# A change to a kernel

A Trainium2 kernel in Tile for eight cores. Each change is traced through the code before it is run; then its result is given, and at the end why.

## The inputs

From the reference program:

~~~python
D_MODEL = 1024
BATCH = 1
SEQ = 256
DEPTH = 2
GRID_W = 64
CTX_LEN = 256
HEAD_DIM = 64
ATTN_WIDTH = D_MODEL // 2
N_HEADS = ATTN_WIDTH // HEAD_DIM
N_KV_HEADS = N_HEADS // 4
GQA_GROUP = N_HEADS // N_KV_HEADS
KV_WIDTH = N_KV_HEADS * HEAD_DIM
ROPE_PAIRS = HEAD_DIM // 4
ROPE_THETA = 10000.0
Q_BLOCK = 128
ATTN_SCALE = HEAD_DIM ** -0.5
LRU_WIDTH = D_MODEL // 4
LRU_BLOCKS = 4
LRU_BLOCK = LRU_WIDTH // LRU_BLOCKS
LRU_CONV_W = 4
LRU_PAD = (2, 1)
LRU_C = 8.0
SC_WIDTH = D_MODEL // 4
SC_CONV_W = 3
SC_PAD = (1, 1)
MIX_WIDTH = ATTN_WIDTH + LRU_WIDTH + SC_WIDTH
IN_WIDTH = ATTN_WIDTH + 2 * KV_WIDTH + 2 * LRU_WIDTH + 3 * SC_WIDTH
D_FF = (8 * D_MODEL // 3 + 127) // 128 * 128
N_MOD = 9
EPS = 1e-6
kernel_name = 'hymba_style_diffusion_hybrid_block'
~~~

The reference program's inputs, by name, type and shape, before any split over the cores:

~~~text
x: bfloat16 [1, 256, 1024]
c: bfloat16 [1, 1024]
ctx: bfloat16 [1, 256, 1024]
c_ctx: bfloat16 [1024]
w_mod: bfloat16 [2, 1024, 9216]
b_mod: bfloat16 [2, 9216]
norm_g: bfloat16 [2, 3, 1024]
w_ffn_in: bfloat16 [2, 2, 1024, 5632]
w_ffn_out: bfloat16 [2, 2, 2816, 1024]
w_in: bfloat16 [2, 1024, 2048]
q_norm_g: bfloat16 [2, 64]
k_norm_g: bfloat16 [2, 64]
lru_conv_w: bfloat16 [2, 4, 256]
lru_conv_b: bfloat16 [2, 256]
lru_wa: bfloat16 [2, 2, 4, 64, 64]
lru_ba: bfloat16 [2, 2, 256]
lru_wx: bfloat16 [2, 2, 4, 64, 64]
lru_bx: bfloat16 [2, 2, 256]
lru_lambda: bfloat16 [2, 2, 256]
sc_conv_w: bfloat16 [2, 3, 256]
sc_conv_b: bfloat16 [2, 256]
grp_norm_g: bfloat16 [2, 1024]
w_out: bfloat16 [2, 1024, 1024]
final_norm_g: bfloat16 [1024]
~~~

## The kernel

This version passes the check below. Parts that the changes do not touch are left out, as marked.

~~~python
import math
import ml_dtypes
import numpy as np
from concourse import mybir
import concourse.bass as bass
from concourse.kernels.custom_comms.mesh import tile_mesh_einops_device
AF = mybir.ActivationFunctionType
OP = mybir.AluOpType
AX = mybir.AxisListType
BF = mybir.dt.bfloat16
F32 = mybir.dt.float32
F16 = mybir.dt.float16
G8 = [list(range(8))]
ALL = ("core_a", "core_b", "hbm")
CL = 44.0
N = 256
HN = 128
DFF = 352
CH = ((0, 128), (128, 128), (256, 96))
TW = 131
MAGIC = 1597463007.0
def input_shard_spec():
    return {
        "w_ffn_out": (None, None, ALL, None),
        "w_out": (None, None, ALL),
    }
# ... lines 27 to 53 left out
def kernel(tc, ins, outs):
# ... lines 55 to 65 left out
    SILU, EXP = "silu_and_others", "natural_log_exp_and_others"
    def load_table(name):
        if table[0] != name:
            nc.scalar.preload_act_table_set(name)
            table[0] = name
    def act(out, in_, func, **kw):
        need = {AF.Exp: "natural_log_exp_and_others", AF.Ln: "natural_log_exp_and_others", AF.Silu: "silu_and_others"}.get(func)
        if need:
            load_table(need)
        i = nc.scalar.activation(out, in_, func, **kw)
        last[0] = i
        return i
    V = nc.vector
    last = [None]
    def mm(*a, **k):
        last[0] = nc.tensor.matmul(*a, **k)
        return last[0]
    ET = mybir.EngineType
    I32 = mybir.dt.int32
    with tc.sbuf_pool(name="w", bufs=1) as wp, tc.sbuf_pool(name="c", bufs=1) as cp, \
# ... lines 86 to 94 left out
        PA = cp.tile([40, 128], BF, name="PA")
        wmA = wp.tile([128, 8, 256], BF, name="wm256")
# ... lines 97 to 100 left out
        bc = cp.tile([128, 392], BF, name="bc")
# ... lines 102 to 104 left out
        xin = [sp.tile([128, 2, 1024], BF, name=f"rx{h}") for h in range(2)]
        xsrc = [ins[nm][0].rearrange("(a p) n -> p a n", p=128) for nm in ("ctx", "x")]
        e(out=xin[0][:], in_=xsrc[0])
        win, wout, wmx, wmo, wmd = {}, {}, {}, {}, {}
# ... lines 109 to 115 left out
        def later(cost, out, in_):
            queue.append((cost, out, in_, key[0]))
# ... lines 118 to 121 left out
        def used(*k):
            uses[k] = uses.get(k, 0) + 1
        def closed(k):
            g = gates.get(k)
            return g is not None and uses.get(g, 0) < (1 if g[0] == "mod" else 2)
        def ensure(k):
            while any(q[3] == k for q in queue):
                issue(next(i for i, q in enumerate(queue) if q[3] == k))
            return arr[k]
        def issue(j):
            cost, o, i_, k = queue.pop(j)
            credit[0] -= cost
            dma[0] = max(dma[0], now[0]) + cost
            arr.setdefault(k, Ev())
            if not any(q[3] == k for q in queue):
                arr[k].t = dma[0] + 2.0
            i = e(out=o, in_=i_)
            if last[0] is not None and now[0] > 0:
                tc.add_manual_dep(i.ins, last[0].ins.name,
                                  mybir.DependencyInfo(mybir.DependencyClass.Sync, mybir.DependencyReason.DATA),
                                  reason="pace")
        def pump(us):
            credit[0] += us
            while credit[0] > 0:
                j = next((j for j, q in enumerate(queue) if not closed(q[3])), None)
                if j is None:
                    credit[0] = 0.0
                    break
                issue(j)
        def load_win(l, f):
            key[0] = ("win", l, f)
            a = wp.tile([128, 8, 704], BF, name="win", bufs=2)
            v = ins["w_ffn_in"][l, f].rearrange("(k p) n -> p k n", p=128)
            for q in range(4):
                ks = slice(q * 2, q * 2 + 2)
                for g in range(2):
                    later(0.55, a[:, ks, g * DFF:(g + 1) * DFF], v[:, ks, bass.ds(pid * DFF + 2816 * g, DFF)])
            win[l, f] = a
        def load_wout(l, f):
            key[0] = ("wou", l, f)
            b = wp.tile([128, 3, 1024], BF, name="wou", bufs=2)
            o = ins["w_ffn_out"][l, f]
            later(0.75, b[:, 0, :], o[0:128])
            later(0.75, b[:, 1, :], o[128:256])
            later(0.6, b[0:96, 2, :], o[256:352])
            wout[l, f] = b
        def load_mod(l, m0, m1, bufs):
            key[0] = ("mod", l, m0)
            n = (m1 - m0) * 128
            t = wp.tile([128, 8, n], BF, name=f"wm{n}", bufs=bufs)
            step = 4 if n < 700 else 2
            for q in range(0, 8, step):
                later(0.36 * n * step / 512, t[:, q:q + step, :], wmv[l][:, q:q + step, bass.ds(1024 * m0 + pid * n, n)])
            wmd[l, m0] = t
        def load_mix(l):
            key[0] = ("mix", l)
            a = wp.tile([128, 8, 384], BF, name=f"wmx{l}")
            b = wp.tile([128, 8, 128], BF, name=f"wmo{l}")
# ... lines 180 to 190 left out
        PR = cp.tile([26, 2, 128], BF, name="PR")
        V.memset(PR[:], 0.0)
        PM = cp.tile([26, 128], BF, name="PM")
        V.memset(PM[:], 0.0)
        do = bass.ds(pid * 128, 128)
        fc = cp.tile([128, 640], F32, name="fc")
        gwt = cp.tile([128, 2, 2, 64], BF, name="gw")
        gw = [gwt[:, :, l] for l in range(2)]
        ocol = bass.ds(odd * 32, 32)
        def p(k, out, in_):
            key[0] = k
            later(0.4, out, in_)
        def params():
# ... lines 204 to 207 left out
            g(out=PM[2:10, 32:64], in_=cw[:, other])
            g(out=PM[10:12, 0:96].rearrange("p (a c) -> p a c", a=3), in_=cwb[:, own].unsqueeze(1).broadcast_to([2, 3, 32]))
            g(out=PM[10:12, 96:128], in_=cwb[:, other])
            g(out=PM[12:14, 64:128].rearrange("p (d c) -> p d c", d=2), in_=ins["lru_ba"][:, :, own])
# ... lines 212 to 224 left out
        load_win(0, 0)
        key[0] = "x1"
        later(1.6, xin[1][:], xsrc[1])
        load_mod(0, 2, 5, 1)
        p("pr", PR[13:22], ins["b_mod"].rearrange("l (m e) -> m l e", m=9)[:, :, do])
        p("pr", PR[22:25], ins["norm_g"].rearrange("l n e -> n l e")[:, :, do])
        p("pr", PR[25:26, 0], ins["final_norm_g"].unsqueeze(0)[:, do])
        load_wout(0, 0)
        key[0] = "par"
# ... lines 234 to 252 left out
        gsel = bc[:, 256:260]
        oneb = bc[:, 260:261]
        idh = cp.tile([128, 128], F16, name="idh")
        sfill = cp.tile([128, N], F16, name="sfill")
        id0 = cp.tile([128, 128], F32, name="id0")
        eps = cp.tile([128, 1], F32, name="eps")
        one = cp.tile([128, 1], F32, name="one")
        cl = cp.tile([128, 1], F32, name="cl")
        PC = cp.tile([128, 2, 26], F32, name="PC")
        PX = cp.tile([128, 2, 13], F32, name="PX")
        PCA = cp.tile([128, 40], F32, name="PCA")
        rbt = [[cp.tile([128, 258], F32, name=f"rb{h}{i}") for i in range(2)] for h in range(2)]
        rbi = [0, 0]
        def small(shape, dt=F32):
            return pS_.tile(shape, dt, name="s")
        PE, ACT, DVE, POOL = "PE", "ACT", "DVE", "POOL"
        class Task:
            def __init__(self, gen, t, pri):
                self.gen, self.ready, self.pri, self.done = gen, t, pri, Ev()
                self.req = None
# ... lines 273 to 275 left out
        slots = {"a": [0.0] * 3, "o": [0.0] * 3, "s": [0.0] * 2}
        def put(tag):
            slots[tag].append(cur[0].ready)
        def spawn(gen):
            t = Task(gen, cur[0].ready if cur[0] else now[0], cur[0].pri if cur[0] else 0)
            tasks.append(t)
            return t.done
        def advance(t):
            cur[0] = t
            try:
                t.req = next(t.gen)
            except StopIteration:
                t.done.t = t.ready
                tasks.remove(t)
        DYN = True
        LA, LB = 0.2, 0.9
# ... lines 292 to 351 left out
        def rsqrt(src, n, scale, tag, half=True):
            v = sp.tile([128, n], F32, name=f"nv{tag}")
            y = sp.tile([128, n], F32, name=f"ny{tag}")
            a = sp.tile([128, n], F32, name=f"na{tag}")
            y16 = sp.tile([128, n], F16, name=f"nz{tag}")
            yield DVE, 0.07
            V.tensor_scalar(v[:], src, 0.5 * scale, 0.5e-6, OP.mult, OP.add)
            yield DVE, 0.07
            V.tensor_scalar(y[:].bitcast(I32), v[:].bitcast(I32), -0.5, MAGIC - 4194304.0, OP.mult, OP.add)
            for it in range(2):
                if n == 2:
# ... lines 363 to 370 left out
                yield DVE, 0.07
                o = y if it == 0 or not half else y16
                V.scalar_tensor_tensor(o[:], a[:], 1.5, y[:], OP.subtract, OP.mult)
            return y16 if half else y
        def bcast_rows(h, y, out):
            yield "s"
            yield PE, 0.13, 0.25
            ps = small([128, N])
            for t in range(2):
                mm(ps[:, t * 128:(t + 1) * 128], y[:, t:t + 1].to_broadcast([128, 128]), idh[:], start=True, stop=True)
            rb = rbt[h][rbi[h] % 2]
            rbi[h] += 1
            yield ACT, 0.26
            act(rb[:, 0:N], ps[:], AF.Copy)
            put("s")
            out.append(rb)
        xr = [None, None]
        gpr, gate, shs = {}, {}, {}
        def mod_mm(w, nt):
            ps = pS_.tile([128, 72, 2], F32, name="s")
            for j in range(nt):
                for k in range(8):
                    mm(ps[:, j, :], w[:, k, j * 128:(j + 1) * 128], c2[:, k, :], start=(k == 0), stop=(k == 7))
            return ps
        def mod_ag(ps, nt, tag):
            sb = sp.tile([128, nt * 2], F32, name=f"ms{tag}")
            V.tensor_copy(sb[:], ps[:, 0:nt, :].rearrange("p t v -> p (t v)"))
            G = sp.tile([128, 8, nt * 2], F32, name=f"mg{tag}")
            tile_mesh_einops_device(tc, G[:], sb[:], repeat="R p f -> S p R f", replica_groups=G8, stream=2)
            return G
        for l in range(2):
            gpr[l] = cp.tile([128, 3, 2], F32, name=f"gpr{l}")
            gate[l] = cp.tile([128, 3, 2], F32, name=f"gate{l}")
            shs[l] = cp.tile([128, 3, 2, 2], F16, name=f"shs{l}")
        def mod_fin(l, G, m0, m1):
            k = m1 - m0
            md = sp.tile([128, k, 2], F32, name=f"md{m0}")
            gv = G[:].rearrange("p r f -> p (r f)").rearrange("p (m r v) -> p m r v", r=8, v=2)
            yield DVE, 0.07
            V.tensor_copy(md[:].unsqueeze(2), gv[:, :, bass.ds(pid, 1), :])
            yield DVE, 0.07
            V.tensor_tensor(md[:], md[:], PC[:, l, 13 + m0:13 + m1].unsqueeze(2).broadcast_to([128, k, 2]), OP.add)
            for m in range(m0, m1):
                n = m // 3
                yield DVE, 0.07, 0.2
                if m % 3 == 0:
                    V.tensor_copy(shs[l][:, n, :, 0], md[:, m - m0])
                elif m % 3 == 1:
                    V.tensor_scalar(gpr[l][:, n], md[:, m - m0], 1.0, PC[:, l, 22 + n:23 + n], OP.add, OP.mult)
                else:
                    V.tensor_scalar(gate[l][:, n], md[:, m - m0], 1.0 if n == 1 else 0.5, None, OP.mult)
        Tb = [None, None]
        def norm_send(h, gcol, sh):
            S = sp.tile([128, TW], F32, name=f"S{h}", bufs=2)
            sq = sp.tile([128, N], BF, name=f"sq{h}")
            yield ACT, 0.31, 0.0
            act(sq[:], xr[h][:], AF.Square)
            yield DVE, 0.33, 0.5
            V.tensor_scalar(S[:, 0:HN].bitcast(F16), xr[h][:], gcol, None, OP.mult)
            if sh is None:
                V.memset(S[:, HN:HN + 1], 0.0)
            else:
                V.tensor_copy(S[:, HN:HN + 1].bitcast(F16), sh)
            yield "s"
            yield PE, 0.1, 0.3
            ps = small([128, 2])
            for t in range(2):
                mm(ps[:, t:t + 1], sq[:, t * 128:(t + 1) * 128], oneb, start=True, stop=True)
            yield DVE, 0.07
            V.tensor_copy(S[:, HN + 1:TW], ps[:])
            put("s")
            T = sp.tile([128, 8, TW], F32, name=f"T{h}", bufs=2)
            if sh is None:
                stop[0] = False
                spawn(filler(9))
            yield POOL, 0.1, 2.5
            tile_mesh_einops_device(tc, T[:], S[:], repeat="R p f -> S p R f", replica_groups=G8, stream=h)
            Tb[h] = T
        def ssum(h, T):
            ss = sp.tile([128, 2], F32, name=f"ssum{h}")
            yield DVE, 0.09
            V.tensor_reduce(ss[:], T[:, :, HN + 1:TW].rearrange("p r t -> p t r"), AX.X, OP.add)
            return ss
        def rb_newton(h, T, out):
            ss = yield from ssum(h, T)
            y = yield from rsqrt(ss[:], 2, 1.0 / 1024, h)
            yield from bcast_rows(h, y, out)
        def rs_table(ss, n, scale, tag):
            lg = sp.tile([128, n], F32, name=f"lg{tag}")
            y = sp.tile([128, n], F16, name=f"yt{tag}")
            yield ACT, 0.1, 0.25
            act(lg[:], ss, AF.Ln, scale=scale, bias=eps[:])
            yield ACT, 0.1, 0.25
            act(y[:], lg[:], AF.Exp, scale=-0.5)
            return y
        def rb_table(h, T, out, after):
            ss = yield from ssum(h, T)
            yield after
            y = yield from rs_table(ss[:], 2, 1.0 / 1024, h)
            yield from bcast_rows(h, y, out)
        rx = [None, None]
        def rhs(T, k):
            if T.dtype == F16:
                return T[:, k, 0:N + 2]
            return T[:, k, 0:HN + 1].bitcast(F16)
        sev = {}
        def to_table(name, after):
            yield after
            yield ACT, 1.3
            load_table(name)
        NOW = Ev()
        NOW.t = 0.0
        def stage(n):
            cur[0].pri = n
        def ffn(l, f, h, rbgen=None, after=None, tail=False):
            sev.setdefault((l, f, h), Ev())
            yield ensure(("win", l, f))
            W = win[l, f]
            T = Tb[h]
            if tail:
                stop[0] = True
            hid = sp.tile([128, 3, N], F16, name=f"hid{h}")
            rbl = []
            rbe = spawn(rbgen(rbl) if rbgen else rb_newton(h, T, rbl))
            z, sg, evs = {}, {}, []
            tags = {}
            pools = {"a": pa, "o": pO, "s": pS_}
            otags = ["a"] * 3 if tail else ["o"] * 3
            def imm(c, g, ps, k0):
                o, m = CH[c]
                for k in range(k0, k0 + 4):
                    mm(ps[0:m], W[:, k, g * DFF + o:g * DFF + o + m], rhs(T, k), start=(k == 0), stop=(k == 7))
            def ev(c, g, ps):
                m = CH[c][1]
                yield rbe
                yield DVE, 0.34
                rb = rbl[0]
                zz = sp.tile([128, 258], F32, name=f"z{g}{h}", bufs=2)
                V.tensor_tensor(zz[0:m], ps[0:m], rb[0:m], OP.mult)
                put(tags[2 * c + g])
                z[c, g] = zz
            def fin(c):
# ... lines 513 to 518 left out
                sg[c] = sp.tile([128, N], F32, name=f"sg{h}", bufs=2)
# ... lines 520 to 524 left out
                yield DVE, 0.4
                V.scalar_tensor_tensor(hid[0:m, c], zz[0:m, 0:N], zz[0:m, N:N + 1], sg[c][0:m], OP.add, OP.mult)
            fins = []
            for c in range(3):
                for g in range(2):
# ... lines 530 to 534 left out
                    ps = pools[tags[i]].tile([128, 258], F32, name=tags[i])
                    for k0 in (0, 4):
                        yield PE, 0.53, 0.53 + k0 * 0.03
                        imm(c, g, ps, k0)
                    evs.append(spawn(ev(c, g, ps)))
                fins.append(spawn(fin(c)))
            used("imm", l, f)
            yield ensure(("wou", l, f))
            WO = wout[l, f]
            pt = sp.tile([128, 8, N], F16, name=f"pt{h}")
            bank = {}
            def omm(j, cs):
                if j not in bank:
                    bank[j] = pools[otags[j]].tile([128, 2, N], F32, name=otags[j])
                for q in range(2):
                    dd = (2 * j + q) * 128
                    for c in cs:
                        o, m = CH[c]
                        mm(bank[j][:, q, :], WO[0:m, c, dd:dd + 128], hid[0:m, c],
                                     start=(c == 0 and q == 0), stop=(c == 2 and q == 1))
            def oev(j):
                if j % 2 == 0:
                    yield ACT, 0.48
                    act(pt[:, 2 * j:2 * j + 2, :], bank[j][:], AF.Copy)
                else:
                    yield DVE, 0.6
                    V.tensor_copy(pt[:, 2 * j:2 * j + 2, :], bank[j][:])
                put(otags[j])
            yield fins[0]
            yield fins[1]
            yield otags[0] + "3"
            for j in range(3):
                yield PE, 0.53, 0.53
                omm(j, (0, 1))
            yield fins[2]
            oe = []
            for j in range(3):
                yield PE, 0.27, 0.27
                omm(j, (2,))
                oe.append(spawn(oev(j)))
            yield "?oas"
            otags.append(cur[0].choice)
            for cs in ((0, 1), (2,)):
                yield PE, 0.27 * len(cs), 0.27 * len(cs)
                omm(3, cs)
            oe.append(spawn(oev(3)))
            used("omm", l, f)
            for v in oe:
                yield v
            yield POOL, 0.1, 2.5
            rx[h] = sp.tile([128, 8, N], F16, name=f"rx{h}")
            tile_mesh_einops_device(tc, rx[h][:], pt[:], rearrange="R P S F -> S P R F", replica_groups=G8, stream=h)
        stop = [False]
        def filler(cap):
            stage(50)
            yield "s"
            w = small([128, N])
            n = 0
            while not stop[0] and n < cap:
                n += 1
                yield PE, 0.45 if n < 10 else 0.23, 0.24
                for _ in range(2):
                    nc.tensor.matmul(w[:], idh[:], sfill[:], start=True, stop=True)
            put("s")
        def post(l, n, h, gcol, sh):
            yield "s"
            yield PE, 1.0, 1.15
            ps = small([128, N])
            for r in range(8):
                mm(ps[:], idh[:], rx[h][:, r, :], start=(r == 0), stop=(r == 7))
            x2 = sp.tile([128, N], F32, name=f"xr{h}", bufs=2)
            yield DVE, 0.4
            V.scalar_tensor_tensor(x2[:], ps[:], gate[l][:, n, h:h + 1], xr[h][:], OP.mult, OP.add)
            put("s")
            xr[h] = x2
            yield from norm_send(h, gcol, sh)
        mc = {}
        s8s = {}
        def mix_consts(l):
            P = PX[:, l, :]
            cd = cp.tile([64, 4, 128], BF, name=f"cd{l}")
            for j in range(4):
                yield DVE, 0.17, 0.17
                V.tensor_scalar(cd[:, j, :], cbm, P[0:64, 1 + j:2 + j], None, OP.mult)
            sd = cp.tile([128, 3, 32], BF, name=f"sd{l}")
            for j in range(3):
                yield DVE, 0.13, 0.13
                V.tensor_scalar(sd[64:96, j, :], idb[64:96, 64:96], P[64:96, 8 + j:9 + j], None, OP.mult)
            pg = cp.tile([128, 128], F16, name=f"pg{l}")
            yield DVE, 0.2, 0.2
            V.tensor_scalar(pg[:], permf, P[:, 0:1], None, OP.mult)
            cg = cp.tile([128, N], F16, name=f"cosg{l}")
            yield DVE, 0.3, 0.3
            V.tensor_scalar(cg[:], cosf, P[:, 0:1], None, OP.mult)
            gb = cp.tile([128, 1], F32, name=f"gb{l}")
            V.tensor_scalar(gb[:], P[:, 6:7], CL, None, OP.add)
            mc[l] = [cd, sd, pg, cg, gb,
                     cp.tile([64, 512], F16, name=f"kT{l}"), cp.tile([128, 4, 64], F16, name=f"v{l}")]
        def lam_consts(l):
            lam = PX[64:128, l, 7:8]
            t1 = sp.tile([128, 4], F32, name=f"lamt{l}")[64:128]
            yield ACT, 0.18, 0.2
            act(t1[:, 0:1], lam, AF.Relu, scale=-1.0)
            act(t1[:, 1:2], lam, AF.Abs)
            yield ACT, 0.09, 0.25
            act(t1[:, 2:3], t1[:, 1:2], AF.Exp, scale=-1.0)
            yield ACT, 0.09, 0.25
            act(t1[:, 3:4], t1[:, 2:3], AF.Ln, bias=1.0)
            yield DVE, 0.07
            s8 = cp.tile([128, 2], F32, name=f"s8{l}")[64:128]
            V.tensor_tensor(t1[:, 0:1], t1[:, 0:1], t1[:, 3:4], OP.add)
            yield DVE, 0.14, 0.3
            V.tensor_scalar(s8[:, 0:1], t1[:, 0:1], -8.0, None, OP.mult)
# ... lines 648 to 650 left out
        ub = [cp.tile([128, N + 3], F16, name=f"ub{h}") for h in range(2)]
        tb = [cp.tile([128, N + 2], F16, name=f"tb{h}") for h in range(2)]
# ... lines 653 to 657 left out
        def mixer(l, h, full, after, tev):
            P = PX[:, l, :]
            cd, sd, pg, cosg, gb, kT, vs = mc[l]
            T = Tb[h]
            yield ensure(("mix", l))
            WM = wmx[l]
            rbl, pin = [], {}
            def inproj(i):
                yield "a"
                ps = pa.tile([128, 258], F32, name="a")
                for k in range(8):
                    if k % 4 == 0:
                        yield PE, 0.53, 0.53 + k * 0.03
                    mm(ps[:], WM[:, k, i * 128:(i + 1) * 128], rhs(T, k), start=(k == 0), stop=(k == 7))
                pin[i] = ps
            z = [sp.tile([128, 258], F32, name=f"z{i}{h}", bufs=2 if i < 2 else 1) for i in range(3)]
            bias = [t[:, N:N + 1] for t in z]
            rbe = spawn(rb_table(h, T, rbl, after))
            uev, vev, gev, ue = Ev(), Ev(), Ev(), Ev()
            U = ub[h]
            Z = sp.tile([128, N], F16, name=f"Z{h}")
            raw = sp.tile([128, N], F32, name=f"raw{h}")
            gq = sp.tile([128, N], F32, name=f"gq{h}")
            G = gq[96:128]
            def lru():
                yield rbe
                yield DVE, 0.34
                V.tensor_tensor(z[1][:], pin[1][:], rbl[0][:], OP.mult)
                put("a")
                yield ACT, 0.4
                act(U[:, 2:N + 2], z[1][:, 0:N], AF.Identity, bias=bias[1])
# ... lines 689 to 691 left out
                pc = pO.tile([128, N], F32, name="o")
                for j in range(4):
                    mm(pc[:], cd[:, j, :], U[0:64, j:j + N], start=(j == 0), stop=(j == 3))
                uc = sp.tile([128, N], F16, name=f"uc{h}")
                yield ACT, 0.36
# ... lines 697 to 699 left out
                pgt = pO.tile([128, N], F32, name="o")
                for i in range(2):
                    mm(pgt[64 * i:64 * i + 64], gw[l][64:128, i], uc[64:128], start=True, stop=True)
                tg = sp.tile([128, N], F32, name=f"tg{h}")
                yield DVE, 0.33
                V.tensor_scalar(tg[:], pgt[:], gb[:], 0.0, OP.add, OP.max)
                put("o")
                yield ACT, 0.4
                act(tg[:], tg[:], AF.Exp, scale=-1.0, bias=cl[:])
                yield ACT, 0.31
                act(tg[:], tg[:], AF.Ln, bias=1.0)
                ii = sp.tile([64, N], F32, name=f"ii{h}")
                aa = sp.tile([64, N], F32, name=f"aa{h}")
                a2 = sp.tile([64, N], F32, name=f"a2{h}")
                xi = sp.tile([64, N], F32, name=f"xi{h}")
# ... lines 715 to 722 left out
                yield DVE, 0.4, 0.0
                V.scalar_tensor_tensor(ii[:], pc[0:64], P[0:64, 5:6], tg[0:64], OP.add, OP.mult)
                put("o")
                yield ACT, 0.31
                act(a2[:], a2[:], AF.Exp, scale=0.5)
# ... lines 728 to 731 left out
                hf = sp.tile([32, N], F32, name=f"hf{h}")
                hb = sp.tile([32, N], F32, name=f"hb{h}")
# ... lines 734 to 737 left out
                yield DVE, 0.6, 0.0
                V.tensor_tensor_scan(hf[:], aa[0:32], xi[0:32], i0, OP.mult, OP.add)
                yield DVE, 0.6
                V.tensor_tensor_scan(hb[:, ::-1], aa[32:64, ::-1], xi[32:64, ::-1], i1, OP.mult, OP.add)
                hst[l] = (hf, hb)
                lev[l, h].t = cur[0].ready
                if full:
                    hs = sp.tile([128, N], F32, name=f"hs{h}")
                    yield DVE, 0.34
                    V.tensor_tensor(hs[96:128], hf[:], hb[:], OP.add)
                    yield gev
                    yield DVE, 0.34
                    V.tensor_tensor(raw[64:96], hs[96:128], G, OP.mult)
            def attn(pe):
# ... lines 752 to 754 left out
                V.tensor_tensor(z[0][:], pin[0][:], rbl[0][:], OP.mult)
                put("a")
                sq = sp.tile([128, N], BF, name=f"sqA{h}")
                yield ACT, 0.4
                act(sq[:], z[0][:, 0:N], AF.Square, bias=bias[0])
                yield "s"
                yield PE, 0.13
                pn = small([128, N])
                mm(pn[:], blkb, sq[:], start=True, stop=True)
                rq = sp.tile([128, N], F32, name=f"rq{h}")
                yield ACT, 0.36
                act(rq[:], pn[:], AF.Ln, bias=eps[:])
                put("s")
                yield ACT, 0.31
                act(rq[:], rq[:], AF.Exp, scale=-0.5)
                zn = sp.tile([128, N], F16, name=f"zn{h}")
                yield DVE, 0.4
                V.scalar_tensor_tensor(zn[:], z[0][:, 0:N], bias[0], rq[:], OP.add, OP.mult)
                qT = sp.tile([64, N], F16, name=f"qT{h}")
                ksl = kT[:, h * N:(h + 1) * N]
# ... lines 775 to 780 left out
                else:
                    yield "s"
                    yield PE, 0.13, 0.2
                    pp = small([128, N])
                    mm(pp[:], pg[:], zn[:], start=True, stop=True)
                    t1 = sp.tile([128, N], F16, name="rt1")
                    t2 = sp.tile([128, N], F16, name="rt2")
# ... lines 788 to 790 left out
                    V.tensor_tensor(t2[:], pp[:], sinf, OP.mult)
                    put("s")
                    yield DVE, 0.2, 0.0
                    V.tensor_tensor(ksl, t1[64:128], t2[64:128], OP.add)
                    yield DVE, 0.2
                    V.tensor_tensor(qT[:], t1[0:64], t2[0:64], OP.add)
                kev[l, h].t = cur[0].ready
                if not full:
# ... lines 799 to 801 left out
                nk = 2 if h == 0 else 4
                po = [None]
                pev = Ev()
                if (l, h) == (1, 1):
                    spawn(filler(999))
                def soft(t):
                    yield "a"
                    yield PE, 0.2
                    pS = pa.tile([128, 512], F32, name="a")
                    mm(pS[:, 0:nk * 128], qT[:, t * 128:(t + 1) * 128], kT[:, 0:nk * 128], start=True, stop=True)
                    st = sp.tile([128, 4], F32, name=f"smx{h}", bufs=2)
                    yield DVE, 0.33 if h == 0 else 0.6
                    V.tensor_reduce(st[:, 1:2], pS[:, 0:nk * 128], AX.X, OP.max, negate=True)
                    pr = sp.tile([128, 512], F16, name=f"prob{h}", bufs=2)
                    yield ACT, 0.5 if h == 0 else 0.66
                    act(pr[:, 0:nk * 128], pS[:, 0:nk * 128], AF.Exp, bias=st[:, 1:2], accum_out=st[:, 2:3])
                    put("a")
                    yield DVE, 0.07
                    V.reciprocal(st[:, 3:4], st[:, 2:3])
                    dg = sp.tile([128, 128], F16, name=f"dg{h}", bufs=2)
                    yield DVE, 0.1
                    V.tensor_scalar(dg[:], idh[:], st[:, 3:4], None, OP.mult)
                    yield "a"
                    yield PE, 0.1 * nk
                    pT = pa.tile([128, 4, 128], F32, name="a")
                    for kt in range(nk):
                        mm(pT[:, kt, :], pr[:, kt * 128:(kt + 1) * 128], dg[:], start=True, stop=True)
                    PT = sp.tile([128, 4, 128], F16, name=f"PT{h}", bufs=2)
                    yield ACT, 0.27 if h == 0 else 0.48
                    act(PT[:, 0:nk], pT[:, 0:nk], AF.Copy)
                    put("a")
                    yield vev
                    if t == 0:
# ... lines 835 to 839 left out
                    if po[0] is None:
                        po[0] = pO.tile([64, N], F32, name="o")
                    for kt in range(nk):
                        mm(po[0][:, t * 128:(t + 1) * 128], vs[:, kt, :], PT[:, kt, :], start=(kt == 0), stop=(kt == nk - 1))
                e0 = spawn(soft(0))
                yield PE, 0.0, 0.1
                e1 = spawn(soft(1))
                yield e0
                yield e1
                yield ACT, 0.27
                act(raw[0:64], po[0][:], AF.Copy)
                put("o")
            def rest(pe):
                yield rbe
                yield pe
                yield DVE, 0.34
                V.tensor_tensor(z[2][:], pin[2][:], rbl[0][:], OP.mult)
                put("a")
                yield ACT, 0.4
                act(Z[:], z[2][:, 0:N], AF.Identity, bias=bias[2])
                def vt():
                    yield "s"
                    yield PE, 0.15
                    pv = small([128, 2, 64], F16)
                    for t in range(2):
                        nc.tensor.transpose(pv[:, t, :], Z[0:64, t * 128:(t + 1) * 128], idh[0:64, 0:64])
                    yield DVE, 0.13
                    V.tensor_copy(vs[:, 2 * h:2 * h + 2, :], pv[:])
                    put("s")
                    vev.t = cur[0].ready
                def gelu():
                    zg = Z[96:128]
                    k0 = 2.0 * math.sqrt(2.0 / math.pi)
                    Q = nc.gpsimd
                    yield POOL, 0.65
                    Q.tensor_tensor(G, zg, zg, OP.mult)
                    yield POOL, 0.38
                    Q.tensor_scalar(G, G, 0.044715 * k0, k0, OP.mult, OP.add)
                    yield POOL, 0.7
                    Q.tensor_tensor(G, G, zg, OP.mult)
                    yield POOL, 0.38
                    Q.tensor_scalar(G, G, CL, 0.0, OP.add, OP.max)
                    yield ACT, 0.4
                    act(G, G, AF.Exp, scale=-1.0, bias=cl[96:128])
# ... lines 884 to 889 left out
                    gev.t = cur[0].ready
                ev_ = spawn(vt())
                if not full:
                    yield ev_
                    return
                yield PE, 0.0, 0.0
                eg = spawn(gelu())
                yield ue
                yield DVE, 0.2
                V.tensor_tensor(tb[h][64:96, 1:N + 1], Z[64:96], U[64:96, 2:N + 2], OP.mult)
                yield "s"
                yield PE, 0.4
                pcs = small([128, N])
                for j in range(3):
                    mm(pcs[96:128], sd[64:96, j, :], tb[h][64:96, j:j + N], start=(j == 0), stop=(j == 2))
                yield DVE, 0.4
                put("s")
                V.scalar_tensor_tensor(raw[96:128], pcs[96:128], P[96:128, 11:12], U[96:128, 2:N + 2], OP.add, OP.mult)
                yield ev_
                yield eg
            yield from inproj(1)
            e1 = spawn(lru())
            pe0, pe2 = Ev(), Ev()
            e0 = spawn(attn(pe0))
            yield from inproj(0)
            pe0.t = cur[0].ready
            e2 = spawn(rest(pe2))
            yield from inproj(2)
            pe2.t = cur[0].ready
# ... lines 919 to 924 left out
            sqm = sp.tile([128, N], BF, name=f"sqm{h}")
            yield ACT, 0.31, 0.0
            act(sqm[:], raw[:], AF.Square)
            M = sp.tile([128, HN + 8], F32, name=f"M{h}")
            yield DVE, 0.26, 0.45
            V.tensor_scalar(M[:, 0:HN].bitcast(F16), raw[:], P[:, 12:13], None, OP.mult)
            yield "s"
            yield PE, 0.1, 0.3
            ps = small([128, 2, 4])
            for t in range(2):
                mm(ps[:, t, :], sqm[:, t * 128:(t + 1) * 128], gsel, start=True, stop=True)
            yield DVE, 0.07
            V.tensor_copy(M[:, HN:HN + 8], ps[:].rearrange("p t g -> p (t g)"))
            put("s")
            MT = sp.tile([128, 8, HN + 8], F32, name=f"pt{h}")
            yield POOL, 0.1, 2.5
            tile_mesh_einops_device(tc, MT[:], M[:], repeat="R p f -> S p R f", replica_groups=G8, stream=h)
            MTb[h] = MT
        def mix_out(l, h, gcol, sh):
            MT = MTb[h]
            ss = sp.tile([128, 8], F32, name=f"ssm{h}")
            yield DVE, 0.14
            V.tensor_reduce(ss[:], MT[:, :, HN:HN + 8].rearrange("p r m -> p m r"), AX.X, OP.add)
            if (l, h) == (0, 1):
                y = yield from rsqrt(ss[:], 8, 1.0, f"m{h}")
            else:
                y = yield from rs_table(ss[:], 8, 1.0, f"m{h}")
            if l == 1:
                spawn(to_table(SILU, NOW))
            se = sp.tile([128, 2, 128], F16, name=f"sse{h}")
            yield DVE, 0.2
            V.tensor_copy(se[:].rearrange("p t (g c) -> p (t g) c", g=4), y[:].unsqueeze(2).broadcast_to([128, 8, 32]))
            yield "s"
            yield PE, 0.13, 0.25
            ps = small([128, N])
            for t in range(2):
                mm(ps[:, t * 128:(t + 1) * 128], se[:, t], idh[:], start=True, stop=True)
            rm = sp.tile([128, N], F16, name=f"rmx{h}")
            yield ACT, 0.26
            act(rm[:], ps[:], AF.Copy)
            put("s")
            mn = sp.tile([128, 8, N], F16, name=f"rx{h}")
            po = None
            for q in range(4):
                yield DVE, 0.34, 0.35
                V.tensor_tensor(mn[:, 2 * q:2 * q + 2], MT[:, 2 * q:2 * q + 2, 0:HN].bitcast(F16),
                                rm[:].unsqueeze(1).broadcast_to([128, 2, N]), OP.mult)
            yield "s"
            yield PE, 1.05
            po = small([128, N])
            for r in range(8):
                mm(po[:], wmo[l][:, r, :], mn[:, r], start=(r == 0), stop=(r == 7))
            x2 = sp.tile([128, N], F32, name=f"xr{h}", bufs=2)
            yield DVE, 0.4
            V.scalar_tensor_tensor(x2[:], po[:], gate[l][:, 1, h:h + 1], xr[h][:], OP.mult, OP.add)
            put("s")
            xr[h] = x2
            yield from norm_send(h, gcol, sh)
        def startup():
            V.memset(sfill[:], 0.0)
            V.memset(eps[:], 1e-6)
            V.memset(one[:], 1.0 + 2.0 ** -23)
            V.memset(cl[:], CL)
            for h in range(2):
                for i in range(2):
                    nc.gpsimd.memset(rbt[h][i][:], 1.0)
                nc.gpsimd.memset(ub[h][:], 0.0)
                nc.gpsimd.memset(tb[h][:], 0.0)
                V.memset(shs[h][:], 0.0)
            ps = small([128, 16], BF)
            nc.tensor.transpose(ps[:], PA[0:16, :], idb[0:16, 0:16])
            act(c2[:].rearrange("p k v -> p v k"), ps[:].rearrange("p (v k) -> p v k", v=2), AF.Silu)
            V.tensor_copy(id0[:], idb)
            V.tensor_copy(idh[:], idb)
            psA = mod_mm(wmA, 2)
            pump(1.2)
            GA = mod_ag(psA, 2, "A")
            params()
            return GA
        def xsquare(h, t, ss):
            junk = sp.tile([128, 1024], BF, name=f"prob{h}", bufs=2)
            act(junk[:], xin[h][:, t, :], AF.Square, accum_out=ss[:, t:t + 1])
        def xsq(h, out):
            if h == 0:
                ss = ss0
            else:
                ss = sp.tile([128, 2], F32, name=f"ssum{h}")
                for t in range(2):
                    yield ACT, 1.05
                    xsquare(h, t, ss)
            y = yield from rsqrt(ss[:], 2, 1.0 / 1024, h)
            yield from bcast_rows(h, y, out)
        def xown(h):
            yield "s"
            yield PE, 0.25
            t = small([128, N], BF)
            for a in range(2):
                nc.tensor.transpose(t[:, a * 128:(a + 1) * 128], xin[h][:, a, bass.ds(pid * 128, 128)], idb)
            yield DVE, 0.33
            xr[h] = sp.tile([128, N], F32, name=f"xr{h}", bufs=2)
            V.tensor_copy(xr[h][:], t[:])
            put("s")
        def xfin(h, fg, fs, tag):
            pool = pO if tag == "o" else pa
            T = sp.tile([128, 8, 2 * TW], F16, name=f"T{h}", bufs=2)
            def part(b, k0, eng):
                for k in range(k0, k0 + 4):
                    src = b[:, k % 4, :]
                    if eng == DVE:
                        yield DVE, 0.26, 0.26
                        V.tensor_scalar(T[:, k, 0:N], src, fg[:, k, h:h + 1], None, OP.mult)
                    else:
                        yield ACT, 0.36, 0.36
                        act(T[:, k, 0:N], src, AF.Copy, scale=fg[:, k, h:h + 1])
                put(tag)
            es = []
            for q in range(2):
                yield tag
                yield PE, 0.8
                t = pool.tile([128, 4, N], BF, name=tag)
                for k in range(4):
                    for a in range(2):
                        kk = 4 * q + k
                        nc.tensor.transpose(t[:, k, a * 128:(a + 1) * 128], xin[h][:, a, kk * 128:(kk + 1) * 128], idb)
                es.append(spawn(part(t, 4 * q, (DVE, ACT)[q])))
            yield DVE, 0.1
            V.memset(T[:, :, N + 1:N + 2], 0.0)
            V.tensor_copy(T[:, :, N:N + 1], fs[:, :, h:h + 1])
            for v in es:
                yield v
            Tb[h] = T
        def modB():
            yield ensure("pr")
            for l in range(2):
                yield "s"
                yield PE, 0.1
                t = small([128, 26], BF)
                nc.tensor.transpose(t[:], PR[:, l, :], idb[0:26, 0:26])
                yield DVE, 0.1
                V.tensor_copy(PC[:, l, :], t[:])
                put("s")
            ensure(("mod", 0, 2))
            yield from mods(0, 2, 5)
        mev = {k: Ev() for k in ((0, 2), (0, 5), (1, 0), (1, 3), (1, 7))}
        def mods(l, m0, m1):
            yield arr.setdefault(("mod", l, m0), Ev())
            n = m1 - m0
            sb = sp.tile([128, 2 * n], F32, name=f"ms{m0}")
            w = wmd[l, m0]
            for j in range(n):
                yield "s"
                yield PE, 0.25
                ps = pS_.tile([128, 2], F32, name="s")
                for k in range(8):
                    mm(ps[:], w[:, k, j * 128:(j + 1) * 128], c2[:, k, :], start=(k == 0), stop=(k == 7))
                yield DVE, 0.07
                V.tensor_copy(sb[:, 2 * j:2 * j + 2], ps[:])
                put("s")
            used("mod", l, m0)
            G = sp.tile([128, 8, 2 * n], F32, name=f"mg{m0}")
# ... lines 1085 to 1088 left out
        def mcols():
            yield ensure("par")
            yield "s"
            yield PE, 0.1
            t = small([128, 26], BF)
            nc.tensor.transpose(t[:], PM[:], idb[0:26, 0:26])
            yield DVE, 0.1
            for l in range(2):
# ... lines 1097 to 1099 left out
                V.tensor_scalar(PX[0:64, l, 0:1], PX[0:64, l, 0:1], 0.125, None, OP.mult)
            put("s")
        pxe = Ev()
        def mconsts():
            yield from mcols()
            yield from mix_consts(0)
            pxe.t = cur[0].ready
            spawn(lams())
        def nrm(l, n, h):
            return gpr[l][:, n, h:h + 1], shs[l][:, n, h]
        def final():
            T = Tb[1]
            ss = yield from ssum(1, T)
            rc = yield from rsqrt(ss[:], 2, 1.0 / 1024, 1, half=False)
            for t in range(2):
                yield "a"
                yield PE, 0.8
                ps = pa.tile([128, 8, 128], F16, name="a")
                for r in range(8):
                    nc.tensor.transpose(ps[:, r, :], T[:, r, t * 64:(t + 1) * 64].bitcast(F16), idh[:])
                od = sp.tile([128, 5, 128], BF, name="od", bufs=2)
                oa = sp.tile([128, 3, 128], BF, name="oa", bufs=2)
# ... lines 1122 to 1131 left out
        def lams():
            yield pxe
            yield sev[0, 0, 1]
            yield ACT, 1.3, 1.3
            load_table(EXP)
            cev[0].t = cur[0].ready
            for l in range(2):
                yield from lam_consts(l)
                lamev[l].t = cur[0].ready
        def stream0(fg, fs):
            spawn(to_table(SILU, mxt[0, 1]))
            spawn(to_table(EXP, sev[1, 0, 1]))
            yield from xfin(0, fg, fs, "o")
            e0 = spawn(xown(0))
            spawn(modB())
            yield from ffn(0, 0, 0, lambda out: xsq(0, out))
            yield e0
# ... lines 1149 to 1151 left out
            stage(2)
            yield from mixer(0, 0, True, cev[0], mxt[0, 0])
            yield mev[0, 5]
            stage(2.5)
# ... lines 1156 to 1168 left out
        def stream1(fg, fs):
            yield ensure("x1")
            yield from xfin(1, fg, fs, "o")
            e0 = spawn(xown(1))
            spawn(mconsts())
            yield from ffn(0, 0, 1, lambda out: xsq(1, out))
            yield e0
# ... lines 1176 to 1178 left out
            stage(3)
            yield from mixer(0, 1, True, cev[0], mxt[0, 1])
            yield mev[0, 5]
            stage(3.5)
# ... lines 1183 to 1192 left out
            yield from post(1, 0, 1, *nrm(1, 1, 1))
            yield from mixer(1, 1, True, sev[1, 0, 1], mxt[1, 1])
            yield mev[1, 7]
            yield from mix_out(1, 1, *nrm(1, 2, 1))
            yield from ffn(1, 1, 1, tail=True)
            yield from post(1, 2, 1, PC[:, 0, 25:26], None)
            yield from final()
        def stream2():
            yield mev[0, 2]
            yield from mods(0, 5, 9)
            yield from mods(1, 0, 3)
            stage(20)
            yield from mix_consts(1)
            yield from mods(1, 3, 7)
            yield from mods(1, 7, 9)
        with tc.manual_schedule(engines={ET.PE, ET.Activation, ET.DVE}):
            c2 = cp.tile([128, 8, 2], F16, name="c2")
            GA = startup()
            pump(4.5)
            ss0 = sp.tile([128, 2], F32, name="ssum0")
# ... lines 1213 to 1218 left out
            fg = sp.tile([128, 8, 2], F32, name="fg")
            fs = sp.tile([128, 8, 2], F32, name="fs")
# ... lines 1221 to 1229 left out
~~~

## The check

Each version is built for the chip and then run in the instruction-level simulator with its race detector on. The run must end, and the outputs must be finite and agree with the reference within bounds. A version can fail by a data race, a semaphore race, a deadlock, NaN or inf, wrong values, a read of memory that it has not written, or a refusal by the build. The simulator fills memory that was never written with NaN and refuses most reads of bytes that still belong to an earlier tile. Tile gives a tile its slot at its first write; tiles of one tag take their slots in the order in which the code first writes them, while other ready work may be reordered; a deadlock over slots is found when the kernel is built.

## Change 1, to the kernel above

~~~diff
--- before.py
+++ after.py
@@ -420,25 +420,43 @@
                 else:
                     V.tensor_scalar(gate[l][:, n], md[:, m - m0], 1.0 if n == 1 else 0.5, None, OP.mult)
         Tb = [None, None]
-        def norm_send(h, gcol, sh):
+        def resid(h, gate_col, gcol, sh, half):
             S = sp.tile([128, TW], F32, name=f"S{h}", bufs=2)
             sq = sp.tile([128, N], BF, name=f"sq{h}")
-            yield ACT, 0.31, 0.0
-            act(sq[:], xr[h][:], AF.Square)
-            yield DVE, 0.33, 0.5
-            V.tensor_scalar(S[:, 0:HN].bitcast(F16), xr[h][:], gcol, None, OP.mult)
+            x1 = xr[h]
+            x2 = sp.tile([128, N], F32, name=f"xr{h}", bufs=2)
+            xr[h] = x2
+            yield DVE, 0.05, 0.0
             if sh is None:
                 V.memset(S[:, HN:HN + 1], 0.0)
             else:
                 V.tensor_copy(S[:, HN:HN + 1].bitcast(F16), sh)
+            es, us = [], []
             yield "s"
-            yield PE, 0.1, 0.3
-            ps = small([128, 2])
+            ps = small([128, N + 2])
+            def scaled(c):
+                yield DVE, 0.14, 0.25
+                V.tensor_scalar(S[:, 0:HN].bitcast(F16)[:, c], x2[:, c], gcol, None, OP.mult)
+            def update(c):
+                yield DVE, 0.22
+                V.scalar_tensor_tensor(x2[:, c], ps[:, c], gate_col, x1[:, c], OP.mult, OP.add)
+                es.append(spawn(scaled(c)))
+                yield ACT, 0.22
+                act(sq[:, c], x2[:, c], AF.Square)
             for t in range(2):
-                mm(ps[:, t:t + 1], sq[:, t * 128:(t + 1) * 128], oneb, start=True, stop=True)
+                c = slice(t * 128, (t + 1) * 128)
+                yield from half(ps, c)
+                us.append(spawn(update(c)))
+            yield us[0]
+            yield us[1]
+            yield PE, 0.06, 0.2
+            for t in range(2):
+                mm(ps[:, N + t:N + t + 1], sq[:, t * 128:(t + 1) * 128], oneb, start=True, stop=True)
             yield DVE, 0.07
-            V.tensor_copy(S[:, HN + 1:TW], ps[:])
+            V.tensor_copy(S[:, HN + 1:TW], ps[:, N:N + 2])
             put("s")
+            for v in es:
+                yield v
             T = sp.tile([128, 8, TW], F32, name=f"T{h}", bufs=2)
             if sh is None:
                 stop[0] = False
@@ -597,17 +615,11 @@
                     nc.tensor.matmul(w[:], idh[:], sfill[:], start=True, stop=True)
             put("s")
         def post(l, n, h, gcol, sh):
-            yield "s"
-            yield PE, 1.0, 1.15
-            ps = small([128, N])
-            for r in range(8):
-                mm(ps[:], idh[:], rx[h][:, r, :], start=(r == 0), stop=(r == 7))
-            x2 = sp.tile([128, N], F32, name=f"xr{h}", bufs=2)
-            yield DVE, 0.4
-            V.scalar_tensor_tensor(x2[:], ps[:], gate[l][:, n, h:h + 1], xr[h][:], OP.mult, OP.add)
-            put("s")
-            xr[h] = x2
-            yield from norm_send(h, gcol, sh)
+            def half(ps, c):
+                yield PE, 0.53, 0.62
+                for r in range(8):
+                    mm(ps[:, c], idh[:], rx[h][:, r, c], start=(r == 0), stop=(r == 7))
+            yield from resid(h, gate[l][:, n, h:h + 1], gcol, sh, half)
         mc = {}
         s8s = {}
         def mix_consts(l):
@@ -964,22 +976,15 @@
             act(rm[:], ps[:], AF.Copy)
             put("s")
             mn = sp.tile([128, 8, N], F16, name=f"rx{h}")
-            po = None
-            for q in range(4):
-                yield DVE, 0.34, 0.35
-                V.tensor_tensor(mn[:, 2 * q:2 * q + 2], MT[:, 2 * q:2 * q + 2, 0:HN].bitcast(F16),
-                                rm[:].unsqueeze(1).broadcast_to([128, 2, N]), OP.mult)
-            yield "s"
-            yield PE, 1.05
-            po = small([128, N])
-            for r in range(8):
-                mm(po[:], wmo[l][:, r, :], mn[:, r], start=(r == 0), stop=(r == 7))
-            x2 = sp.tile([128, N], F32, name=f"xr{h}", bufs=2)
-            yield DVE, 0.4
-            V.scalar_tensor_tensor(x2[:], po[:], gate[l][:, 1, h:h + 1], xr[h][:], OP.mult, OP.add)
-            put("s")
-            xr[h] = x2
-            yield from norm_send(h, gcol, sh)
+            def half(ps, c):
+                for q in range(4):
+                    yield DVE, 0.21, 0.3
+                    V.tensor_tensor(mn[:, 2 * q:2 * q + 2, c], MT[:, 2 * q:2 * q + 2, 0:HN].bitcast(F16)[:, :, c],
+                                    rm[:, c].unsqueeze(1).broadcast_to([128, 2, 128]), OP.mult)
+                    yield PE, 0.14, 0.0 if q < 3 else 0.25
+                    for r in (2 * q, 2 * q + 1):
+                        mm(ps[:, c], wmo[l][:, r, :], mn[:, r, c], start=(r == 0), stop=(r == 7))
+            yield from resid(h, gate[l][:, 1, h:h + 1], gcol, sh, half)
         def startup():
             V.memset(sfill[:], 0.0)
             V.memset(eps[:], 1e-6)
~~~

### Trace

**Step 1. Hunks in order.**
- Hunk 1 replaces `norm_send(h, gcol, sh)` by `resid(h, gate_col, gcol, sh, half)`. It touches SBUF tags `S{h}`, `sq{h}`, `xr{h}` and `T{h}`, and PSUM tag `s`. The `s` tile grows from `[128, 2]` to `[128, N + 2]` and holds two data halves plus two sum columns. New tasks are `scaled(c)` and `update(c)`, with event lists `es` and `us`.
- Hunk 2 turns `post` into a `half` that accumulates eight identity matmuls over columns `c`, followed by `resid`.
- Hunk 3 makes `mix_out` compute `mn` per half and per `q`, with matmuls between, followed by `resid`. Its own `s` tile `po` goes away.

**Step 2. Loop by hand, `post`.** For t=0, `c` is 0:128, and r=0..7 go into `ps[:, 0:128]` with start at r=0 and stop at r=7. `update(0:128)` is then spawned. For t=1, `c` is 128:256 and the eight matmuls follow. Does the late spawn see a changed `c`? `update(c)` and `scaled(c)` take it as a parameter, bound when the generator is made, so each task keeps its own slice.

**Step 3. Shared PSUM bank.** The tile is 258 × 4 = 1032 bytes, inside 2048, so both halves and columns 256, 257 share one bank. Does the start of half 1 destroy half 0? The Trainium skill's PSUM page says `first_mm` clears bits over the bank, not data. Group 0 has already issued its r=7, so nothing accumulates there again; its data stays readable. The sum columns start only after `yield us[0]` and `yield us[1]`, when both halves have been consumed. Each is a one-matmul group.

**Step 4. In `mix_out` the group spans yields.** Half 1 issues q=0 with r=0,1 (start at r=0), then q=1, q=2, and q=3 with r=6,7 (stop at r=7). Between them `update(0)` may put a DVE read of `ps[:, 0:128]`. Could another start hit this bank midway? The only other writer of this tile is the sum pair, placed after both updates. A PE write against a DVE read in one bank would collide on the chip, as that page warns. Here both are accesses to one Tile tensor, and the bank tracker orders any two engines on the same bank, so it becomes a wait. A synchronised read of the finished columns 0:128 during half 1's open group is permitted and leaves the bits alone, so half 1 continues accumulating.

**Step 5. Slots of `s`.** `slots["s"]` has two entries. The old path took one, put it, and took another; now one is held from `yield "s"` to `put("s")` after the copy of `ps[:, N:N + 2]`. Does the holder wait for something that needs another `s`? Both `half` bodies yield only PE and DVE; `update` yields DVE and ACT; `scaled` yields DVE. None asks for a slot. `filler(999)` in mixer (1,1) can keep one entry until the tail `ffn` sets `stop[0]`, and mix_out(1,1) then shares the other. Its `s` uses are sequential: the row broadcast puts before `resid` asks, so it progresses.

**Step 6. First-write order.** `ps = small(...)` is now called before the yields, and in `mix_out` the first matmul comes after a DVE product. Another task may write an `s` tile meanwhile. Since the slot is taken at the first write, the early call reserves nothing. The counter still bounds live holders at two: the unwritten `ps` plus one other. When `ps` is first written, at most one other tile is unreleased, and the readers of earlier ones were emitted before their `put`. No cycle forms.

**Step 7. `xr{h}`.** `x1 = xr[h]` is taken before `xr[h] = x2`. Who writes `x2` before it is read? `update` writes `x2[:, c]` with `scalar_tensor_tensor`; only then does it spawn `scaled(c)` and issue the Square on the same slice. With `bufs=2`, `x2` takes the slot of the tile before `x1`, whose last readers came in the previous `resid`. No printed code reads `xr[h]` in the window; the halves read `rx[h]`, `MT` and `rm`.

**Step 8. Is all of `S` written before the send?** Column 128 comes from the memset or the `sh` copy. F16 columns 0:128 and 128:256 of `S[:, 0:HN].bitcast(F16)` come from the two `scaled` tasks, filling F32 columns 0:64 and 64:128. Columns 129:131 come from the PSUM copy. `es` is filled inside `update`; could the loop over it run while it is short? The append comes before each update ends, and both `us` were awaited, so `es` has two entries. The send is emitted after them, and Tile orders it after those writes.

**Step 9. `sq`.** Halves are written by ACT at the end of each update. The sum matmuls follow both `us`, so each `sq[:, t * 128:(t + 1) * 128]` has its writer emitted first. The previous use of `sq{h}` ended in matmuls of the previous `resid` of the same stream.

**Step 10. Earlier read of `sh`.** The copy of `sh` now precedes the residual matmuls. Can it precede its producer in code order? The removed body contained no wait on a `mev`; any such wait is at the call. For `mix_out(1, 1)` it is `yield mev[1, 7]`, after mods(1,3,7) has produced m=6 in the same `stream2`. For layer 0, `mev[0, 5]` covers m=5..8. The waits before some `post` calls lie in left-out lines of stream0 and stream1 and are not judged. The `shs` tiles are zeroed in `startup` in any case, so no unwritten bytes arise.

**Step 11. Operand legality.** The `mn` product has out `[128, 2, 128]`, `MT` bitcast F16 sliced `[128, 2, 128]`, and `rm[:, c]` broadcast to the same; all SBUF, starting at partition 0. `scalar_tensor_tensor` has a single PSUM tensor input, `ps[:, c]`, and x1 in SBUF; the engine's limit of one PSUM tensor is respected. `gate_col` and `gcol` are `[128, 1]` F32. Matmul operand dtypes are as before: idh and rx both F16, sq and oneb both BF, with wmo against mn unchanged. Column offset 256 is 1024 bytes, aligned.

**Step 12. Buffers held longer.** `mn` has tag `rx{h}` and is written in eight pieces; the second half is written before its matmuls per `q`. `MT` (tag `pt{h}`) is read until half 1 ends; the next `pt{h}` write is in the later `ffn` of the same stream. No new SBUF tag appears, and PSUM still uses one bank per tile.

**Step 13. Removed name and values.** Both printed callers of `norm_send` are replaced; unseen lines are not guessed at. The arithmetic is unchanged: same eight terms per column, same gate, same F16 scaling and sums, with no altered rounding except possible PE ordering, which is still r=0..7.

**Step 14. Weighing.** No fault was found. The riskiest access is the DVE read of `ps[:, 0:128]` while half 1's group is open in the same bank; it is closed by bank ordering on the single tile, by `start=(r == 0)` clearing bits only, and by `yield us[0]` / `yield us[1]` before the sum columns. Second is the longer hold of the `s` slot, closed because no task inside asks for another. The forecast is that the version passes, with residual risk in the unseen scheduler and stream lines.

Verdict before the run: it passes the check (chance of passing: 86 in 100).

### Result

The version passed the check.

## Why change 1 passed

A near version read memory that it had not written, or went out of bounds:

~~~text
concourse.bass_interp.WorkerFailure: Worker process crashed during simulation: 1 (exit code 1), 2 (exit code 1), 3 (exit code 1), 4 (exit code 1), 5 (exit code 1), 6 (exit code 1), 8 (exit code 1)
Worker 1 raised RuntimeError: Attempt to read data for sbuf tensor sq0_1192 (id: 192) accessed memory that's potentially conflicting with
- sq0_609 (line 425, id: 98)
~~~

From that version to this one:

~~~diff
--- before.py
+++ after.py
@@ -432,5 +432,5 @@
             else:
                 V.tensor_copy(S[:, HN:HN + 1].bitcast(F16), sh)
-            es = []
+            es, us = [], []
             yield "s"
             ps = small([128, N + 2])
@@ -447,7 +447,7 @@
                 c = slice(t * 128, (t + 1) * 128)
                 yield from half(ps, c)
-                es.append(spawn(update(c)))
-            yield es[0]
-            yield es[1]
+                us.append(spawn(update(c)))
+            yield us[0]
+            yield us[1]
             yield PE, 0.06, 0.2
             for t in range(2):
~~~

The easiest place to break is the pair of sum matmuls, `mm(ps[:, N + t:N + t + 1], sq[:, t * 128:(t + 1) * 128], oneb, ...)`. They must be emitted after the Square of both halves. `yield us[0]` and `yield us[1]` ensure that, because `us` receives only the two `update` events, while `update` appends its `scaled` events to `es`.

The near version put both kinds into `es`. While `half` of t=1 yields, `update` of t=0 can run `es.append(spawn(scaled(c)))`. The list then begins update 0, scaled 0, update 1, so `yield es[1]` waits for scaled 0. The t=1 sum matmul can then be emitted before `act(sq[:, c], x2[:, c], AF.Square)` of columns 128:256. The tag `sq{h}` has no `bufs=` argument, and those bytes still belong to the earlier tile. That fits the refused read of `sq0_1192` conflicting with `sq0_609`; the message names the tiles. The only printed reads of `sq` are the two sum matmuls, and `es[0]` is always update 0, so the t=0 matmul follows its own Square and the reader is the t=1 matmul.

The rule comes from the code and the check's statement: the simulator refuses most reads of bytes that still belong to an earlier tile, so this matmul's read is legal only after the tile's own write, and here emission order is set by which event is awaited.

On a chip. No chip run of this version is shown, and a pass in the simulator leaves that open.

The trace in hindsight. The forecast was right. Step 9, with the `es` and `us` check of step 8, decided it: both `us` events precede the sum matmuls, and `es` holds two entries by then. One clause of step 6 is too broad: in `rest` the read of `pcs` is emitted just after its `put("s")`, not before it, but no yield stands between them, so no other task can write an `s` tile first. The last step ranked the PSUM read during an open group as riskiest, while the near version failed on `sq`, which the trace had closed without saying why two lists are needed. Steps 5 and 6 rested partly on the left-out task scheduler and pool lines; step 10 left the waits before some `post` calls open. The pass settles these for this build and simulation.

To carry over. When a change splits work into spawned tasks that themselves append events to a list, list which task appends in which order, and check that each indexed wait names the event of the task that writes the bytes read next.
